# A change to a kernel

A Trainium2 kernel in raw Bass. Each change is traced through the code before it is run; then its result is given, and at the end why.

## The inputs

From the reference program:

~~~python
D_MODEL = 1024
BATCH = 1
SEQ = 256
DEPTH = 2
MEM_LEN = 256
N_MIXERS = 2
N_LAYERS_A = (DEPTH + 1) // 2
N_LAYERS_B = DEPTH // 2
MEM_HEADS = 4
MEM_HEAD_DIM = 128
MEM_W = MEM_HEADS * MEM_HEAD_DIM
CHUNK = 128
A_WIDTH = D_MODEL
A_GROUPS = 8
A_GROUP_DIM = A_WIDTH // A_GROUPS
MLA_HEADS = 8
Q_LORA = 512
KV_LORA = 256
NOPE_DIM = 128
ROPE_DIM = 64
V_DIM = 128
QK_DIM = NOPE_DIM + ROPE_DIM
ROPE_BASE = 10000.0
Q_BLOCK = 128
N_GROUPS = 4
EXPERTS_PER_GROUP = 8
N_EXPERTS = N_GROUPS * EXPERTS_PER_GROUP
TOP_K = 2
EXPERT_FF = 256
TOKEN_BLOCK = 2048
EPS = 1e-6
N_A_LAYERS = (DEPTH + 1) // 2
N_B_LAYERS = DEPTH // 2
HEAD_DIM = 64
ATTN_SCALE = HEAD_DIM ** -0.5
A_DILATED = ((128, 1), (512, 4), (2048, 16))
A_N_GROUPS = 3
A_HEADS_PER_GROUP = D_MODEL // HEAD_DIM
A_HEADS = A_N_GROUPS * A_HEADS_PER_GROUP
A_GROUP_WIDTH = A_HEADS_PER_GROUP * HEAD_DIM
A_IN_COLS = A_N_GROUPS * 3 * A_GROUP_WIDTH
B_HEADS = D_MODEL // HEAD_DIM
B_WIDTH = B_HEADS * HEAD_DIM
def setup_inputs(seed=0):
    out = dict(first_inputs(seed))
    for name, value in second_inputs(seed + 1).items():
        if name != "x":
            out[name + "_2"] = value
    return out
def setup_inputs(seed=0):
    import zlib
    import numpy as np
    out = dict(_drawn_inputs(seed))
    spreads = {}
    factors = {'mem_norm_g': 3.932,
     'mem_qn_g': 2.844,
     'mem_kn_g': 4.848,
     'b_q_norm_g': 5.319,
     'b_kv_norm_g': 2.891,
     'b_qn_g': 3.58,
     'b_kn_g': 3.843,
     'moe_b_group': 5.043,
     'moe_b_expert': 4.476,
     'b_ada_2': 2.771,
     'norm_mix_2': 8.0,
     'norm_ffn_2': 3.989,
     'rel_bias_2': 4.653,
     'a_q_norm_2': 8.0,
     'a_k_norm_2': 8.0,
     'b_f_bias_2': 41.877,
     'b_q_norm_2': 8.0,
     'b_k_norm_2': 8.0,
     'router_group_b_2': 8.0,
     'router_expert_b_2': 8.0}
    for name, (base, spread) in spreads.items():
        noise = np.random.default_rng([zlib.crc32(name.encode()), seed]).standard_normal(out[name].shape)
        drawn = base * np.exp(spread * noise) if base else spread * noise
        out[name] = __import__('jax').numpy.asarray(drawn.astype(out[name].dtype))
    for name, factor in factors.items():
        out[name] = (out[name] * factor).astype(out[name].dtype)
    return out
~~~

## The kernel

This version passes the check below. Parts that the changes do not touch are left out, as marked.

~~~python
from contextlib import ExitStack
import numpy as np
import concourse.bass as bass
from concourse import mybir
F32 = mybir.dt.float32
F32R = mybir.dt.float32r
I32 = mybir.dt.int32
U32 = mybir.dt.uint32
BF16 = mybir.dt.bfloat16
ALU = mybir.AluOpType
ACT = mybir.ActivationFunctionType
X = mybir.AxisListType.X
P = 128
T = 256
TT = T // P
# ... lines 16 to 21 left out
FF = 256
PIECE = 2048
BANK = 512
S2 = 2 * T
# ... lines 26 to 32 stand in the diff
        self.base = 0
    def at(self, n):
        return self.sem, self.base + n
    def passed(self, n):
        self.base += n
# ... lines 38 to 73 left out
        self.sem, self.n = sem, 0
# ... lines 75 to 79 left out
    out, at = [], 0
# ... lines 81 to 85 left out
def build(nc, A, out, stop=99):
    ctx = ExitStack()
    with ctx:
# ... lines 89 to 96 left out
        def sbuf(stack, name, shape, dt=F32):
            uniq[0] += 1
            return stack.enter_context(nc.sbuf_tensor(f"{name}_{uniq[0]}", shape, dt))
# ... lines 100 to 106 left out
        PS = ctx.enter_context(nc.psum_tensor("PS", [P, 8, BANK], F32))
# ... lines 108 to 114 left out
        def expert_pieces(n, aside):
            def gate_up(e):
                return [(e, 0), (e + 1, 0), (e, 1), (e + 1, 1)]
            order = gate_up(0)
            for e in range(0, n, 2):
                if e + 2 < n:
                    order += gate_up(e + 2)
# ... lines 122 to 141 left out
        c_moe0 = experts("moe0", 32, ASIDE[0])
# ... lines 143 to 146 left out
        c_moe1 = experts("moe1", 32, ASIDE[1])
        c_ain2 = weight("a_w_in_2", 8, [512] * 18)
        c_aout2 = weight_amid("a_w_out_2", 8, [512] * 2, [1, 0], 2)
        c_moe2 = experts("moe2", 16, ASIDE[2])
        c_bin2 = weight("b_w_in_2", 8, [512] * 3 + [16] + [512] * 3)
        c_bout2 = weight_amid("b_w_out_2", 8, [512] * 2, [1, 0], 2)
        c_moe3 = experts("moe3", 16, ASIDE[3])
# ... lines 154 to 171 left out
        zero = sbuf(ctx, "zero", [P, BANK], BF16)
# ... lines 173 to 271 left out
        def rms_rows_passed():
            for s, n in ((sq_ready, 1), (ms_ready, 1), (rt_ready, 1), (xn_ready, TT)):
                s.passed(n)
# ... lines 275 to 277 left out
        def norm_to_T(src, gain, shift, dst, keep=None, normed=False):
            with ExitStack() as st:
# ... lines 280 to 284 left out
                def _(act):
                    if not normed:
                        on_act(act)
                    for b in (0, 1):
                        act.wait_ge(*xt_ready.at(b + 1))
                        for k in (2 * b, 2 * b + 1):
                            nc.scalar.activation(dst[:, k, :], PS[:, b, (k % 2) * T:(k % 2 + 1) * T], ACT.Identity,
                                                 scale=gain[:, k:k + 1],
# ... lines 293 to 317 left out
            xt_ready.passed(4)
# ... lines 319 to 328 left out
        def modulation(l, n, halves):
            lo, hi = n
            dlink(nc.vector.tensor_tensor(mod[:, l, lo:hi], ada_out[:, 48 * l + lo:48 * l + hi], col("b_ada_2", hi - lo, 48 * l + lo), ALU.add))
            for w in halves:
                at, name = ((8, "norm_mix_2"), (32, "norm_ffn_2"))[w]
                nc.vector.scalar_tensor_tensor(mod_gain[:, l, w, :], mod[:, l, at:at + 8], 1.0, col(name, 8, 8 * l), ALU.add, ALU.mult)
        def project_rows(srcT, k, first, widths, evac, cut=BANK, ada=None, after=None, aside=None, router=None, gate=None, ada_last=0, shift=None):
# ... lines 336 to 352 left out
            with nc.Block() as block:
# ... lines 354 to 366 left out
                def _(pe):
                    if aside:
                        aside["tensor"](pe)
                    if gate is not None:
                        for j in range(KT):
                            last = nc.tensor.matmul(PS[:, 6 + j // 4, (j % 4) * P:(j % 4 + 1) * P],
                                                    gate[:, j:j + 1].to_broadcast([P, P]), ident[:], start=True, stop=True)
# ... lines 374 to 409 left out
                def _(dve):
                    nonlocal after
                    done = 0
                    if gate is not None:
# ... lines 414 to 417 left out
                    for i, (c, t, o, n, b) in enumerate(units):
# ... lines 419 to 431 left out
                        if i % 2 == 1 or evac.only == "dve":
# ... lines 433 to 436 left out
                            elif sum(ada):
# ... lines 438 to 474 left out
        def project_heads(srcT, first, jobs, aside=None):
            turns = [i for i, job in enumerate(jobs) if job["hd"]]
            with ExitStack() as st:
# ... lines 478 to 494 left out
                def _(pe):
                    def turn(q):
                        pe.wait_ge(*normed.at(q + 1))
                        if q >= 2:
                            pe.wait_ge(*taken_a.at(q - 1))
                            pe.wait_ge(*taken_b.at(q - 1))
                        for b in range(2):
                            for i in range(4):
                                k, t = 2 * b + i // 2, i % 2
                                last = nc.tensor.transpose(PS[:, 4 + 2 * (q % 2) + b, i * P:(i + 1) * P],
                                                           z[:, q % 2, t, k * P:(k + 1) * P], ident[:])
                            last.then_inc(turned.sem, 1)
# ... lines 507 to 586 left out
        def project_heads_split(srcT, first, jobs, splits=3, rows=None, norm=None, side=None, load_last=None):
            turns = [i for i, job in enumerate(jobs) if job["hd"]]
            with ExitStack() as st:
# ... lines 590 to 622 left out
                def _(pe):
                    def turn(q):
                        pe.wait_ge(*normed.at(q + 1))
                        if q >= 2:
                            pe.wait_ge(*taken_a.at(q - 1))
                            pe.wait_ge(*taken_b.at(q - 1))
                        for b in range(2):
                            for i in range(4):
                                k, t = 2 * b + i // 2, i % 2
                                last = nc.tensor.transpose(PS[:, 4 + 2 * (q % 2) + b, i * P:(i + 1) * P],
                                                           z[:, q % 2, t, k * P:(k + 1) * P], ident[:])
                            last.then_inc(turned.sem, 1)
# ... lines 635 to 719 left out
                def _(dve):
                    def low(i, ks):
                        if i >= len(jobs):
                            return
                        if ks[0] == 0:
                            dve.wait_ge(*stream.landed(chunk(i)))
                        w = stream.view(chunk(i), KT)
                        for k in ks:
                            dve.wait_ge(*w_high.at(KT * i + k + 1))
                            nc.vector.tensor_tensor(wk[:, (KT * i + k) % splits, 1, :], w[:, k, :], wk[:, (KT * i + k) % splits, 0, :].bitcast(F32),
                                                    ALU.subtract).then_inc(w_low.sem, 1)
                        if ks[-1] == KT - 1:
                            dve.wait_ge(*w_low.at(KT * i + KT))
                            nc.vector.sem_inc(chunk_used, 1)
# ... lines 734 to 744 left out
                    for i, job in enumerate(jobs):
# ... lines 746 to 758 left out
                        low(i + 1, range(splits + 2, splits + 3))
# ... lines 760 to 763 left out
                        low(i + 1, range(splits + 3, KT))
                        low(i + 2, range(0, splits))
# ... lines 766 to 772 left out
            for s, k in ((h_even, KT // 2), (h_odd, KT // 2), (h_low, KT), (xt_ready, 4 if norm is not None else 0)):
                s.passed(k)
            for s in (w_high, w_low, w_used):
                s.passed(KT * len(jobs))
            for s, k in ((copied, len(jobs)), (turned, 2 * len(turns)), (squared, len(turns)),
                         (mean_ready, len(turns)), (root_ready, len(turns)), (normed, len(turns)), (taken_a, len(turns)), (taken_b, len(turns))):
                s.passed(k)
        def rows_to_T(jobs):
            moved, taken = sig("t_ready"), sig("t_taken")
            banks = [jobs[i:i + 4] for i in range(0, len(jobs), 4)]
            with nc.Block() as block:
                @block.tensor
                def _(pe):
                    for b, group in enumerate(banks):
                        if b >= 8:
                            pe.wait_ge(*taken.at(b - 7))
                        for i, (src, dst, scale) in enumerate(group):
# ... lines 790 to 792 left out
                def empty(eng, b):
                    for i, (src, dst, scale) in enumerate(banks[b]):
                        n = src.shape[1]
                        ps = PS[0:n, b % 8, i * P:(i + 1) * P]
                        if eng is nc.scalar:
                            if scale is None:
                                last = nc.scalar.copy(dst, ps)
                            else:
                                last = nc.scalar.activation(dst, ps, ACT.Copy, scale=scale)
                        elif scale is None:
                            last = nc.vector.tensor_copy(dst, ps)
                        else:
                            last = nc.vector.tensor_scalar(dst, ps, scale, None, ALU.mult)
# ... lines 806 to 819 left out
            moved.passed(len(banks))
            taken.passed(len(banks))
        def attention(heads, causal, key_bias=None, key_loaded=None, row_scale=None):
# ... lines 823 to 829 left out
            with ExitStack() as st:
# ... lines 831 to 838 left out
                def _(pe):
# ... lines 840 to 854 left out
                    def turn(i):
                        pe.wait_ge(*probs_ready.at(i + 1))
                        if i >= 1:
                            pe.wait_ge(*pT_ready.at(i))
                        for y in range(2):
                            for b, (kt, t) in enumerate(blocks):
                                last = nc.tensor.transpose(PS[:, 4 + y, b * P:(b + 1) * P],
                                                           p[:, i % 3, y, at[t] + kt * P:at[t] + (kt + 1) * P], ident[:])
                        last.then_inc(pT_moved.sem, 1)
# ... lines 864 to 880 left out
                    for i in range(n + 3):
                        if i < n:
                            scores(i)
                        if 2 <= i <= n + 1:
                            turn(i - 2)
# ... lines 886 to 923 left out
                def _(act):
                    for i in range(n + 2):
# ... lines 926 to 931 left out
                        if i < n:
# ... lines 933 to 935 left out
                            for t in range(TT):
                                for y in range(2):
                                    dst = p[:, i % 3, y, at[t]:at[t] + width[t]]
                                    src = PS[:, 2 * (i % 2) + y, at[t]:at[t] + width[t]] if key_bias is None else dst
                                    scale = -1.0 if key_bias is not None else 1.0 if row_scale is None else row_scale[:, t, 2 * i + y:2 * i + y + 1]
                                    last = nc.scalar.activation(dst, src, ACT.Exp, scale=scale,
                                                                bias=mx[:, i % 3, 0 if row_scale is None else 3, t, y:y + 1], accum_out=mx[:, i % 3, 1, t, y:y + 1])
                            last.then_inc(exp_ready.sem, 1)
            for s, k in ((scores_ready, n), (max_ready, n), (exp_ready, n), (probs_ready, n), (pT_moved, n), (pT_ready, n),
                         (out_ready, n), (out_taken, n)):
                s.passed(k)
        def dilated_attention(heads, bias, bias_load):
            n = len(heads) // 2
            with ExitStack() as st:
# ... lines 950 to 973 left out
                def _(pe):
# ... lines 975 to 991 left out
                    def turn(i, j):
                        t, y, kt = PIECES[j]
                        c = 6 * i + j
                        if j == 0:
                            pe.wait_ge(*probs_ready[0].at(i + 1))
                            if i >= 1:
                                pe.wait_ge(*out_taken.at(i))
                        if j == 2:
                            pe.wait_ge(*probs_ready[1].at(i + 1))
                        if c >= 2:
                            pe.wait_ge(*pT_ready.at(c - 1))
                        for s in range(3):
                            last = nc.tensor.transpose(PS[:, 6 + c % 2, s * P:(s + 1) * P], logits(i, t, y)[:, s, kt * P:(kt + 1) * P], ident[:])
                        last.then_inc(pT_moved.sem, 1)
# ... lines 1006 to 1015 left out
                    for i in range(n + 1):
                        if i:
                            turn(i - 1, 0)
                            turn(i - 1, 1)
                        if i < n:
                            scores1(i, 0, (0, 1))
                        if i:
                            turn(i - 1, 2)
                            turn(i - 1, 3)
# ... lines 1025 to 1027 left out
                        if i:
                            turn(i - 1, 4)
                            turn(i - 1, 5)
# ... lines 1031 to 1037 left out
                def _(dve):
# ... lines 1039 to 1041 left out
                    def scale(i, t):
# ... lines 1043 to 1053 left out
                    for i in range(n + 1):
                        if i < n:
                            scale(i, 0)
# ... lines 1057 to 1064 left out
                        if i < n:
                            scale(i, 1)
                @block.scalar
                def _(act):
                    def exp(i, t):
                        for y in range(2):
                            act.wait_ge(*logits_ready[t].at(2 * i + y + 1))
                            last = nc.scalar.activation(logits(i, t, y), logits(i, t, y), ACT.Exp, scale=-1.0,
# ... lines 1073 to 1089 left out
            for t in range(TT):
                for s, k in ((scores_ready, (n, 2 * n)[t]), (logits_ready, 2 * n), (exp_ready, n), (probs_ready, n)):
                    s[t].passed(k)
            for s, k in ((pT_moved, 6 * n), (pT_ready, 6 * n), (out_ready, n), (out_taken, n)):
                s.passed(k)
            for b in bias_loaded:
                b.passed(3 * 16 * n)
        def add_rows(gate):
            def evac(eng, c, n, t, ps):
                r = x[:, t, c:c + n]
                if gate is not None:
                    dlink(nc.vector.tensor_tensor(ps, ps, gate[:, c:c + n], ALU.mult))
# ... lines 1102 to 1105 left out
        def far_from_here(name, at, back, program):
            dense_programs[name].append((at, back, nc.cur_bb, [(s, s.base) for s in names.values()], program))
        def place_dense_programs(name, eng):
            for n, (at, back, ahead_of_branch, bases, program) in enumerate(dense_programs[name]):
# ... lines 1110 to 1116 left out
                if n + 1 < len(dense_programs[name]) or back[0] == "r":
                    ENGINES[name].br(back)
        ENGINES = {"tensor": nc.tensor, "scalar": nc.scalar, "vector": nc.vector, "gpsimd": nc.gpsimd}
        def moe(m, first, E, gain, shift, gate, then):
# ... lines 1121 to 1123 left out
            NP = E // 2
            XB = ((0, 1, 2, 3), (4, 5, 6, 7))
            wr, br = router_weights(m)
            with ExitStack() as st:
# ... lines 1128 to 1134 left out
                slot_of = sbuf(st, "slot_of", [P, NP])
# ... lines 1136 to 1149 left out
                hr = sbuf(st, "hidden_rows", [P, 2, 2, FF])
# ... lines 1151 to 1154 left out
                back = sbuf(st, "back", [P, 2, P], F32R)
                slot_w = sbuf(st, "slot_w", [P, 2, 1])
                aside = ASIDE[m]
                first_down = sbuf(st, "first_down", [P, 2, PIECE])
                aside_at = [first_down[:, 0, :], first_down[:, 1, :], hT[:].rearrange("p k t -> p (k t)"), mem_kv[:]][0:aside]
# ... lines 1160 to 1168 stand in the diff
                hid = flat[:, 2048:3072].rearrange("p (b f t) -> p b f t", b=2, f=2)
                cb = flat[:, 3072:4096].rearrange("p (j t) -> p j t", j=4)
                combT = flat[0:E, 4096:4096 + T]
# ... lines 1172 to 1189 left out
                down_ready, picked_ready, back_ready, slot_w_ready = sig("down_ready"), sig("picked_ready"), sig("back_ready"), sig("slot_w_ready")
                y_high, y_low, combined, y_ready = sig("y_high"), sig("y_low"), sig("y_combined"), sig("y_ready")
                y_gated, rows_gated = sig("y_gated"), sig("rows_gated")
# ... lines 1193 to 1217 left out
                def _(sp):
# ... lines 1219 to 1224 left out
                    if then == "store":
                        for n in range(2 * TT):
                            c, t = n // TT, n % TT
                            sp.wait_ge(*x_added.at(n + 1))
                            nc.sync.dma_start(out[:, t, c * BANK:(c + 1) * BANK], x[:, t, c * BANK:(c + 1) * BANK]).then_inc(out_stored.sem, 16)
                        sp.wait_ge(*out_stored.at(16 * 2 * TT))
                @block.gpsimd
                def _(pool):
                    def padded(t):
                        return xsT[:].rearrange("p k t s -> p k (t s)")[:, :, t * HALF:S2 + 2 * HALF]
                    def first_windows(starts):
                        pool.wait_ge(*tail_zeroed.at(1))
                        for h in range(2):
                            ks = slice(4 * h, 4 * h + 4)
# ... lines 1239 to 1264 left out
                    for i in range(1, NP):
# ... lines 1266 to 1277 left out
                def _(pe):
# ... lines 1279 to 1292 left out
                    if gate is not None:
                        for k in range(KT):
                            last = nc.tensor.matmul(PS[:, 6 + k // 4, (k % 4) * P:(k % 4 + 1) * P],
                                                    gate[:, k:k + 1].to_broadcast([P, P]), ident[:], start=True, stop=True)
                        last.then_inc(gate_made.sem, 1)
                    keep_busy(3, 18 if gate is None else 3)
# ... lines 1299 to 1303 left out
                    for h in range(2):
                        for t in range(TT):
# ... lines 1306 to 1308 left out
                            elif t == 1 and gate is not None:
# ... lines 1310 to 1316 left out
                    def rows_by_half(bank, columns):
                        for j, column in enumerate(columns):
                            for t in range(TT):
                                last = nc.tensor.matmul(PS[t * WIN:(t + 1) * WIN, bank, j * P:(j + 1) * P],
                                                        sc[:, column, t:t + 1].to_broadcast([P, WIN]), ident[:], start=True, stop=True)
# ... lines 1322 to 1341 left out
                    def down_all(e):
# ... lines 1343 to 1345 left out
                        for f2 in range(2):
                            for t in range(TT):
                                for c in range(2):
                                    last = nc.tensor.matmul(PS[:, 2 * t + c, :], hid[:, e % 2, f2, t * P:(t + 1) * P],
                                                            wd[:, f2, c * BANK:(c + 1) * BANK], start=False,
                                                            stop=e == E - 1 and f2 == 1, skip_group_check=True)
                        last.then_inc(dense_down.sem, 1)
                    def gate_up(i, half_of_k):
                        for y in range(2):
                            pe.wait_ge(*stream.landed(piece(2 * i + y, half_of_k)))
                        if i == 0 and half_of_k == 1:
                            pe.wait_ge(*win_ready.at(8))
                        if half_of_k == 0:
                            pe.wait_ge(*win_ready.at(4 * (i + 1) + (4 if i else 0)))
                            if i >= 2:
                                pe.wait_ge(*turn_taken.at(i - 1))
                        for k in range(4 * half_of_k, 4 * half_of_k + 4):
                            for q in range(4):
                                lanes = slice(q * HALF, (q + 1) * HALF)
                                last = nc.tensor.matmul(PS[lanes, 4 + i % 2, :].rearrange("p (g f) -> p g f", g=2),
                                                        xf[:, i % 2, k, lanes], gate_up_weights(2 * i + q % 2, k),
                                                        start=k == 0, stop=k == KT - 1)
                        last.then_inc((half_ready, z_ready)[half_of_k].sem, 1)
                    def turn(i):
                        pe.wait_ge(*hid_ready.at(i + 1))
# ... lines 1371 to 1383 stand in the diff
                                    last = nc.tensor.matmul(PS[lanes, 6 + c, :], hs[:, i % 2, f2, lanes],
                                                            down_weights(2 * i + q % 2)[:, f2, c * BANK:(c + 1) * BANK], start=f2 == 0, stop=f2 == 1)
                            last.then_inc(down_ready.sem, 1)
                    def combine(i):
                        if i == 0:
                            pe.wait_ge(*rank_rows_taken.at(1))
# ... lines 1390 to 1395 stand in the diff
                                    lanes = slice(t * WIN, (t + 1) * WIN)
                                    last = nc.tensor.matmul(PS[:, 2 * t + c, :], back[lanes, i % 2, :], yk(i, h, c)[lanes],
                                                            start=i == 0 and h == 0, stop=i == NP - 1 and h == 1, skip_group_check=True)
                            if i == NP - 1:
                                last.then_inc(y_ready.sem, 1)
                            elif c == 1:
                                last.then_inc(combined.sem, 1)
                    pe.wait_ge(*table_ready.at(1))
                    def every_token(pe):
# ... lines 1405 to 1423 left out
                        for b in range(4):
                            pe.wait_ge(*xt_taken.at(4 + b + 1))
                            nc.tensor.matmul(PS[:, b, :], zero[:, 0:P], zero[:], start=True, stop=False, skip_group_check=True)
# ... lines 1427 to 1433 left out
                        nc.tensor.sem_inc(half_ready.sem, NP)
                        nc.tensor.sem_inc(z_ready.sem, NP)
                        nc.tensor.sem_inc(turned.sem, NP)
                        nc.tensor.sem_inc(down_ready.sem, 2 * NP)
                        nc.tensor.sem_inc(combined.sem, NP - 1)
                        pe.wait_ge(*dense_down.at(E))
                        nc.tensor.sem_inc(y_ready.sem, 2)
                    far_from_here("tensor", f"many_{m}", block.end_bb, every_token)
                    nc.tensor.br_cond(fits(nc.tensor) > 0, on_true=f"few_{m}", on_false=f"many_{m}")
                    nc.switch_bb(f"few_{m}")
# ... lines 1444 to 1461 stand in the diff
                    nc.tensor.sem_inc(gate_ready.sem, E)
                    nc.tensor.sem_inc(rs_rows.sem, 1)
                    nc.tensor.sem_inc(ct_ready.sem, 1)
# ... lines 1465 to 1469 left out
                def _(act):
# ... lines 1471 to 1476 left out
                    for t in range(TT):
                        nc.scalar.activation(xn_split[:, 0, t], x[:, t, :], ACT.Copy, scale=rs[:, t:t + 1]).then_inc(xn_high.sem, 1)
                    if gate is not None:
# ... lines 1480 to 1485 left out
                    for h in range(2):
                        for t in range(TT):
                            b = 2 * h
                            act.wait_ge(*xs_ready.at(4 * h + 2 * t + 1))
                            for k in (2 * b, 2 * b + 1):
                                last = nc.scalar.activation(xsT[:, k, t, 0:T], PS[:, XB[t][b], (k % 2) * T:(k % 2 + 1) * T], ACT.Identity,
                                                            scale=gain[:, k:k + 1], bias=shift[:, k:k + 1] if shift is not None else 0.0)
# ... lines 1493 to 1499 left out
                    def every_token(act):
                        take_ranks_and_weights(act)
                        act.wait_ge(*ct_ready.at(1))
                        nc.scalar.copy(combT, PS[0:E, 4, 0:T]).then_inc(ct_sb.sem, 1)
                        for e in range(E):
                            act.wait_ge(*gate_ready.at(e + 1))
                            if e >= 2:
                                act.wait_ge(*hid_ready.at(e - 1))
                            nc.scalar.activation(sg[:, e % 2, :], PS[:, 4 + e % 2, :], ACT.Silu).then_inc(silu_ready.sem, 1)
                        nc.scalar.sem_inc(y_high.sem, 2 * NP)
                    far_from_here("scalar", f"every_silu_{m}", f"rejoin_act_{m}", every_token)
                    before_branch = nc.cur_bb
                    nc.scalar.br_cond(fits(nc.scalar) > 0, on_true=f"silu_{m}", on_false=f"every_silu_{m}")
                    nc.switch_bb(f"silu_{m}", parent=before_branch)
                    def high(i):
                        for c in range(2):
                            act.wait_ge(*down_ready.at(2 * i + c + 1))
                            if c == 1 and 2 * i + 1 >= aside:
                                nc.scalar.sem_inc(chunk_used, 2 if 2 * i >= aside else 1)
                            if c == 0:
# ... lines 1520 to 1526 stand in the diff
                                nc.scalar.copy(yk(i, 0, c), gated[:, c, :]).then_inc(y_high.sem, 1)
                    nc.scalar.sem_inc(ct_sb.sem, 1)
                    nc.scalar.activation(stat[:, 2, 30:31], ones_f[:, 0:1], ACT.Silu)
                    take_ranks_and_weights(act)
                    for i in range(NP):
# ... lines 1532 to 1535 left out
                        nc.scalar.activation(hr[:, i % 2, 0, :], PS[:, 4 + i % 2, 0:FF], ACT.Silu).then_inc(silu_ready.sem, 1)
                        if i:
                            high(i - 1)
                    high(NP - 1)
                    nc.scalar.sem_inc(silu_ready.sem, E - NP)
# ... lines 1541 to 1544 left out
                    if then == "norm":
                        for n in range(2 * TT):
                            c, t = n // TT, n % TT
                            act.wait_ge(*x_added.at(n + 1))
                            nc.scalar.activation(junk[:, 0:BANK], x[:, t, c * BANK:(c + 1) * BANK], ACT.Square, accum_out=stat[:, 0, n:n + 1]).then_inc(sq_ready.sem, 1)
# ... lines 1550 to 1553 left out
                        nc.scalar.activation(x_normed[:, 1, :], x[:, 1, :], ACT.Copy, scale=rs[:, 1:2])
# ... lines 1555 to 1558 left out
                def _(dve):
# ... lines 1560 to 1651 left out
                    for q in range(4):
                        lanes = slice(q * HALF, (q + 1) * HALF)
                        of = slice(q // 2 * E + q % 2, (q // 2 + 1) * E, 2)
                        nc.vector.tensor_scalar(w2[lanes, 0, 0:NP], tot[lanes, 0, of], col("lane")[lanes], None, ALU.is_gt).then_inc(lanes_ready.sem, 1)
                    for q in range(4):
                        lanes = slice(q * HALF, (q + 1) * HALF)
                        of = slice(q // 2 * E + q % 2, (q // 2 + 1) * E, 2)
                        dve.wait_ge(*lanes_ready.at(q + 1))
                        nc.vector.scalar_tensor_tensor(slot_of[lanes], tot[lanes, 1, of], col("lane_next")[lanes], w2[lanes, 0, 0:NP], ALU.add, ALU.mult).then_inc(lanes_ready.sem, 1)
                    dve.wait_ge(*table_ready.at(1))
                    def every_token(dve):
# ... lines 1663 to 1691 left out
                        dve.wait_ge(*dense_down.at(E))
                        nc.vector.sem_inc(chunk_used, 3 * E - aside - dense_used(E - 3))
                        nc.vector.sem_inc(turn_taken.sem, NP)
                        nc.vector.sem_inc(picked_ready.sem, NP)
                        nc.vector.sem_inc(back_ready.sem, NP)
                        nc.vector.sem_inc(slot_w_ready.sem, NP)
                        nc.vector.sem_inc(y_low.sem, 2 * NP)
                        if gate is not None:
                            nc.vector.sem_inc(y_gated.sem, 2 * NP)
                            for t in range(TT):
                                ps = PS[:, 2 * t:2 * t + 2, :].rearrange("p b n -> p (b n)")
                                nc.vector.tensor_tensor(ps, ps, grow[:], ALU.mult).then_inc(rows_gated.sem, 1)
                    far_from_here("vector", f"every_product_{m}", f"rejoin_dve_{m}", every_token)
# ... lines 1705 to 1707 left out
                    def hidden(i):
                        dve.wait_ge(*silu_ready.at(i + 1))
                        nc.vector.tensor_tensor(hr[:, i % 2, 1, :], PS[:, 4 + i % 2, FF:2 * FF], hr[:, i % 2, 0, :], ALU.mult).then_inc(hid_ready.sem, 1)
                    def take_turned(i):
                        dve.wait_ge(*turned.at(i + 1))
                        nc.vector.tensor_copy(hs[:, i % 2].rearrange("p f s -> p (f s)"), PS[:, 4 + i % 2, 0:FF]).then_inc(turn_taken.sem, 1)
                    def slots(i):
                        if i == 0:
                            dve.wait_ge(*lanes_ready.at(8))
                            dve.wait_ge(*rank_rows_taken.at(1))
                            dve.wait_ge(*weight_rows_taken.at(1))
                        nc.vector.tensor_scalar(picked[:], ranks, slot_of[:, i:i + 1], None, ALU.is_equal).then_inc(picked_ready.sem, 1)
                        dve.wait_ge(*picked_ready.at(i + 1))
                        nc.vector.tensor_tensor_reduce(weighed[:], picked[:], weights, 1.0, 0.0, ALU.mult, ALU.add,
                                                       slot_w[:, i % 2, :]).then_inc(slot_w_ready.sem, 1)
                        if i >= 2:
                            dve.wait_ge(*combined.at(i - 1))
                        nc.vector.tensor_tensor(back[:, i % 2, :], picked[:, 0:P], picked[:, P:2 * P], ALU.add).then_inc(back_ready.sem, 1)
                    def gate_rows(i, c):
                        if gate is None:
                            return
                        dve.wait_ge(*down_ready.at(2 * i + c + 1))
                        dve.wait_ge(*slot_w_ready.at(i + 1))
                        nc.vector.scalar_tensor_tensor(gated[:, c, :], PS[:, 6 + c, :], slot_w[:, i % 2, :], grow[:, c * BANK:(c + 1) * BANK],
                                                       ALU.mult, ALU.mult).then_inc(y_gated.sem, 1)
                    def low(i, c):
                        dve.wait_ge(*y_high.at(2 * i + c + 1))
                        high = yk(i, 0, c).bitcast(F32)
                        if gate is None:
                            nc.vector.scalar_tensor_tensor(yk(i, 1, c), PS[:, 6 + c, :], slot_w[:, i % 2, :], high,
                                                           ALU.mult, ALU.subtract).then_inc(y_low.sem, 1)
# ... lines 1739 to 1762 stand in the diff
                    nc.vector.sem_inc(c_ready.sem, 1)
                    nc.vector.sem_inc(comb_parts.sem, 2)
                    nc.vector.sem_inc(up_taken.sem, E)
# ... lines 1766 to 1770 left out
                    if gate is not None:
                        dve.wait_ge(*rows_gated.at(TT))
                    for c in range(2):
                        dve.wait_ge(*y_ready.at(c + 1))
                        for t in range(TT):
                            r = x[:, t, c * BANK:(c + 1) * BANK]
# ... lines 1777 to 1788 left out
                        nc.vector.br(block.end_bb)
                        place_dense_programs("vector", dve)
                for s in (gate_ready, up_ready, silu_ready, hid_ready, up_taken, dense_down):
                    s.passed(E)
                for s in (half_ready, z_ready, turned, turn_taken, picked_ready, back_ready, slot_w_ready):
                    s.passed(NP)
                for s in (down_ready, y_high, y_low):
                    s.passed(2 * NP)
                win_ready.passed(4 * NP + 4)
                norms = 2 if then == "norm" else 1
                for s, k in ((xt_ready, 8), (xt_taken, 8), (sq_ready, TT + (2 * TT if then == "norm" else 0)), (ms_ready, norms), (rt_ready, norms),
                             (rs_ready, norms), (xn_high, TT), (xn_low, TT), (gate_made, gate is not None), (gate_taken, gate is not None),
                             (r_ready, 1), (c_ready, 1), (comb_parts, 2), (rank_made, 1), (rank_rows, 1), (exp_in, 2), (exp_out, 2), (picks_ready, 1),
                             (rank_ready, 1), (gather_ready, TT), (xs_ready, KT), (xs_taken_act, KT // 2), (xs_taken_dve, KT // 2),
                             (weight_made, 1), (weight_rows, 1), (weight_rows_taken, 1), (rank_rows_taken, 1), (offsets_made, 1), (windows_known, 1), (table_ready, 1), (tail_zeroed, 1), (lanes_ready, 8), (rs_rows, 1), (h_scaled, KT), (h_shifted, KT),
                             (ct_ready, 1), (ct_sb, 1), (c_stored, 16), (y_ready, 2), (x_added, 2 * TT), (combined, NP - 1), (y_gated, 2 * NP if gate is not None else 0), (rows_gated, TT if gate is not None else 0), (down_loaded, 16 * aside), (out_stored, 16 * 2 * TT if then == "store" else 0)):
                    s.passed(int(k))
                for s in cb_loaded:
                    s.passed(16 * (E // 4))
# ... lines 1808 to 1846 left out
        def memory_keys():
            with ExitStack() as st:
# ... lines 1849 to 1855 left out
                MEM, ROWS, KEY = slice(0, 2), slice(2, 4), slice(16, 24)
# ... lines 1857 to 1903 left out
                def _(act):
# ... lines 1905 to 1912 left out
                    for b in range(2):
                        act.wait_ge(*turned.at(b + 1))
                        for k in (2 * b, 2 * b + 1):
                            nc.scalar.activation(hT[:, k, :], PS[:, b, (k % 2) * T:(k % 2 + 1) * T], ACT.Copy, scale=gain[:, k:k + 1]).then_inc(taken_act.sem, 1)
# ... lines 1917 to 1925 left out
                    for t in range(TT):
# ... lines 1927 to 1929 left out
                        last = nc.scalar.activation(z[:, t, :], PS[:, 4 + t, :], ACT.Copy, scale=stat[:, 3, t:t + 1])
# ... lines 1931 to 1937 left out
                    nc.scalar.activation(mv[:, 0, :], PS[:, 6, :], ACT.Copy, scale=stat[:, 3, 0:1])
# ... lines 1939 to 1942 left out
                    nc.scalar.activation(mv[:, 1, :], PS[:, 7, :], ACT.Copy, scale=stat[:, 3, 1:2])
                    gain = col("norm1_g", 8, 0)
                    for b in range(2):
                        act.wait_ge(*x_turned.at(b + 1))
                        for k in (2 * b, 2 * b + 1):
                            nc.scalar.activation(hT[:, k, :], PS[:, X_BANKS[b], (k % 2) * T:(k % 2 + 1) * T], ACT.Copy, scale=gain[:, k:k + 1])
# ... lines 1949 to 1980 left out
            for s, n in ((turned, 4), (taken_act, 5), (taken_dve, 5), (summed, 2), (meant, 2), (rooted, 2), (factor, 2), (product, 4), (copied, 1), (squared, 1),
                         (key_mean, 1), (key_root, 1), (normed, 1), (x_normed0, TT), (keys_turned, 2), (x_turned, 4)):
                s.passed(n)
        memory_keys()
        start.close()
        class MemoryPart:
# ... lines 1987 to 2000 left out
            def passed(self):
                for s in (self.q_ready, self.q_taken, self.squared, self.scores_ready, self.bias_ready, self.exp_ready, self.probs_ready,
                          self.turned, self.pT_ready, self.out_ready, self.out_taken):
                    s.passed(2)
                for s in (self.sums_ready, self.mean_ready, self.root_ready, self.factor_ready):
                    s.passed(1)
# ... lines 2007 to 2047 left out
            def act_queries(self, act, i):
                act.wait_ge(*self.q_ready.at(i + 1))
                ps = PS[:, 4 + i, :].rearrange("p (h t) -> p h t", h=2)
                nc.scalar.activation(self.qT[:, 2 * i:2 * i + 2, :], ps, ACT.Copy, scale=mem_gain[:, self.layer, 1:2]).then_inc(self.q_taken.sem, 1)
# ... lines 2052 to 2055 left out
            def act_exp(self, act, i):
                act.wait_ge(*self.bias_ready.at(i + 1))
                for y in range(2):
                    for t in range(TT):
                        last = nc.scalar.activation(self.p[:, i, y, t * T:(t + 1) * T], self.banks(i)[:, y, t * T:(t + 1) * T], ACT.Exp,
                                                    scale=self.f[:, 2, 2 * i + y, t:t + 1], bias=self.mx[:, i, 1, y, t:t + 1],
# ... lines 2062 to 2104 left out
        if stop >= 1:
            with ExitStack() as st:
# ... lines 2107 to 2133 left out
                def _(pe):
                    def gate(i):
# ... lines 2136 to 2154 left out
                    gate(0)
                    gate(1)
                    memory.pe_sums(pe)
                    gate(2)
                    memory.pe_scores(pe, 0)
                    memory.pe_scores(pe, 1)
                    gate(3)
# ... lines 2162 to 2187 left out
                def _(act):
                    def gate(i):
# ... lines 2190 to 2193 left out
                    for c in range(2):
                        for t in range(TT):
                            act.wait_ge(*v_ready.at(2 * c + t + 1))
                            nc.scalar.activation(v[:, t, c * BANK:(c + 1) * BANK], PS[:, 2 * c + t, :], ACT.Gelu).then_inc(v_taken.sem, 1)
# ... lines 2198 to 2203 left out
                    gate(0)
                    gate(1)
# ... lines 2206 to 2284 left out
        if stop >= 3:
            with ExitStack() as st:
# ... lines 2287 to 2293 left out
                with ExitStack() as s2:
# ... lines 2295 to 2329 left out
                    def _(pe):
# ... lines 2331 to 2379 left out
                        def turn(first, rows, per_bank):
                            for b in range(per_bank):
                                begin(first + b)
                                for j in range(2):
                                    for t in range(TT):
                                        last = nc.tensor.transpose(bank(first + b)[:, (2 * j + t) * P:(2 * j + t + 1) * P], rows(2 * b + j, t), ident[:])
                                last.then_inc(unit_ready.sem, 1)
# ... lines 2387 to 2415 left out
                    def _(act):
# ... lines 2417 to 2421 left out
                        def take_q(t):
                            for o in range(3):
                                n = Q + 3 * t + o
                                act.wait_ge(*unit_ready.at(n + 1))
                                nc.scalar.copy(q[:, t].rearrange("p h d -> p (h d)")[:, o * BANK:(o + 1) * BANK], bank(n)).then_inc(taken_act.sem, 1)
# ... lines 2427 to 2441 left out
                        for n in range(Z, ZT):
# ... lines 2443 to 2445 left out
                            nc.scalar.activation(z[:, t, 512 * c:512 * c + w], bank(n)[:, 0:w], ACT.Copy, scale=rs[:, t:t + 1]).then_inc(taken_act.sem, 1)
# ... lines 2447 to 2478 left out
                        for n in range(QN, 33):
                            if by_act[n]:
                                act.wait_ge(*unit_ready.at(n + 1))
                                if n < QR:
                                    nc.scalar.activation(columns_of(n), bank(n), ACT.Copy, scale=qg[:, 1:2]).then_inc(taken_act.sem, 1)
# ... lines 2484 to 2637 left out
        if stop >= 8:
            with ExitStack() as st:
# ... lines 2640 to 2650 left out
                class ForgetSums:
# ... lines 2652 to 2655 left out
                    def passed(self):
                        for s, k in ((self.made, 1), (self.magnitude, 1), (self.log, 1), (self.sums, 1), (self.stored, 16)):
                            s.passed(k)
# ... lines 2659 to 2704 left out
def kernel(**inputs):
# ... lines 2706 to 2710 left out
        parts, at = [], 0
# ... lines 2712 to 2738 left out
    for m in range(4):
# ... lines 2740 to 2742 left out
        E = wg.shape[0]
# ... lines 2744 to 2768 left out
    col_at, at = {}, 0
# ... lines 2770 to 2797 left out
~~~

## The check

Each version is built for the chip and then run in the instruction-level simulator with its race detector on. The run must end, and the outputs must be finite and agree with the reference within bounds. A version can fail by a data race, a semaphore race, a deadlock, NaN or inf, wrong values, a read of memory that it has not written, or a refusal by the build. The simulator fills memory that was never written with NaN and refuses most reads of bytes that still belong to an earlier tile. The race detector takes semaphore waits and drains, with what follows from them, as order. Queue order serves between TensorE's matmuls and transposes, except in the row-tile case below; on another engine it does not order a compute instruction's write after an earlier compute instruction's read, whatever the distance. It also counts as data races, when nothing orders them, two engines on one PSUM bank and 32-partition quadrant, reads included; two matmuls from different row tiles of one tiling mode into one bank and quadrant; and two Pool instructions in which different Q7 cores both read or both write the same 16 partitions, the cores being counted from each operand's start partition. A wait on an engine's compute instruction covers its earlier compute instructions. Most reads of SBUF or PSUM bytes last written under another tensor's name are refused, padding included.

## Change 1, to the kernel above

~~~diff
--- before.py
+++ after.py
@@ -26,7 +26,7 @@
 HALF = 32
 WIN = 2 * HALF
 LIMIT = HALF
-ASIDE = (3, 4, 2, 2)
+ASIDE = (3, 4, 3, 3)
 class Signal:
     def __init__(self, sem):
         self.sem = sem
@@ -1160,9 +1160,10 @@
                 h_again = spare[:, 2 * T:2 * T + KT * T].rearrange("p (k t) -> p k t", k=KT)
                 down_loaded = sig("first_down_loaded")
                 rs = stat[:, 3, 0:TT]
+                gated = sbuf(st, "gated_rows", [P, 2, BANK]) if gate is not None else None
+                last_rows = gated[:, 1, :] if gate is not None else hr[:, NP % 2].rearrange("p j f -> p (j f)")
                 def yk(i, part, c):
                     return xn_split[:, i % 2, part, c * BANK:(c + 1) * BANK]
-                gated = sbuf(st, "gated_rows", [P, 2, BANK]) if gate is not None else None
                 flat = xsT[:].rearrange("p k t s -> p (k t s)")
                 sg = flat[:, 0:1024].rearrange("p (b n) -> p b n", b=2)
                 up = flat[:, 1024:2048].rearrange("p (b n) -> p b n", b=2)
@@ -1371,13 +1372,13 @@
                         for f2 in range(2):
                             last = nc.tensor.transpose(PS[:, 4 + i % 2, f2 * P:(f2 + 1) * P], hr[:, i % 2, 1, f2 * P:(f2 + 1) * P], ident[:])
                         last.then_inc(turned.sem, 1)
-                    def down(i):
+                    def down(i, halves=(0, 1)):
                         for y in range(2):
                             pe.wait_ge(*down_landed(2 * i + y))
                         pe.wait_ge(*turn_taken.at(i + 1))
-                        for c in range(2):
+                        for c in halves:
                             if i:
-                                pe.wait_ge(*y_low.at(2 * (i - 1) + c + 1))
+                                pe.wait_ge(*(y_low if gate is None else y_gated).at(2 * (i - 1) + c + 1))
                             for f2 in range(2):
                                 for q in range(4):
                                     lanes = slice(q * HALF, (q + 1) * HALF)
@@ -1390,6 +1391,14 @@
                             pe.wait_ge(*weight_rows_taken.at(1))
                         pe.wait_ge(*back_ready.at(i + 1))
                         for c in range(2):
+                            if i == NP - 1 and c == 1:
+                                pe.wait_ge(*(y_high if gate is None else y_gated).at(2 * NP))
+                                for t in range(TT):
+                                    lanes = slice(t * WIN, (t + 1) * WIN)
+                                    last = nc.tensor.matmul(PS[:, 2 * t + c, :], back[lanes, i % 2, :].bitcast(F32), last_rows[lanes],
+                                                            start=False, stop=True, skip_group_check=True)
+                                last.then_inc(y_ready.sem, 1)
+                                continue
                             pe.wait_ge(*y_low.at(2 * i + c + 1))
                             for h in range(2):
                                 for t in range(TT):
@@ -1444,18 +1453,20 @@
                     gate_up(0, 0)
                     ranks_and_weights()
                     gate_up(0, 1)
-                    for i in range(NP):
-                        if i + 1 < NP:
-                            gate_up(i + 1, 0)
+                    for i in range(NP - 1):
+                        gate_up(i + 1, 0)
                         turn(i)
-                        if i + 1 < NP:
-                            if i:
-                                combine(i - 1)
-                            gate_up(i + 1, 1)
+                        if i:
+                            combine(i - 1)
+                        gate_up(i + 1, 1)
+                        if i + 2 < NP:
                             down(i)
                         else:
-                            down(i)
-                            combine(i - 1)
+                            down(i, (0,))
+                            turn(i + 1)
+                            down(i, (1,))
+                    down(NP - 1)
+                    combine(NP - 2)
                     combine(NP - 1)
                     nc.tensor.sem_inc(dense_down.sem, E)
                     nc.tensor.sem_inc(up_ready.sem, E)
@@ -1520,7 +1531,10 @@
                                 act.wait_ge(*slot_w_ready.at(i + 1))
                                 if i >= 2:
                                     act.wait_ge(*combined.at(i - 1))
-                            if gate is None:
+                            if i == NP - 1 and c == 1:
+                                if gate is None:
+                                    nc.scalar.activation(last_rows, PS[:, 6 + c, :], ACT.Copy, scale=slot_w[:, i % 2, :]).then_inc(y_high.sem, 1)
+                            elif gate is None:
                                 nc.scalar.activation(yk(i, 0, c), PS[:, 6 + c, :], ACT.Copy, scale=slot_w[:, i % 2, :]).then_inc(y_high.sem, 1)
                             else:
                                 act.wait_ge(*y_gated.at(2 * i + c + 1))
@@ -1739,24 +1753,25 @@
                         else:
                             nc.vector.tensor_tensor(yk(i, 1, c), gated[:, c, :], high, ALU.subtract).then_inc(y_low.sem, 1)
                     slots(0)
-                    for i in range(NP):
+                    for i in range(NP - 1):
                         if i:
                             gate_rows(i - 1, 0)
                         hidden(i)
                         if i:
                             gate_rows(i - 1, 1)
                             low(i - 1, 0)
-                        if i and i + 1 < NP:
                             low(i - 1, 1)
                         take_turned(i)
-                        if i + 1 == NP:
-                            low(i - 1, 1)
-                        else:
-                            slots(i + 1)
+                        slots(i + 1)
+                    hidden(NP - 1)
+                    gate_rows(NP - 2, 0)
+                    take_turned(NP - 1)
+                    low(NP - 2, 0)
+                    gate_rows(NP - 2, 1)
+                    low(NP - 2, 1)
                     gate_rows(NP - 1, 0)
                     low(NP - 1, 0)
                     gate_rows(NP - 1, 1)
-                    low(NP - 1, 1)
                     if gate is not None:
                         nc.vector.sem_inc(rows_gated.sem, TT)
                     nc.vector.sem_inc(hid_ready.sem, E - NP)
~~~

### Trace

1. The hunks, in order.
 - `ASIDE` goes from (3, 4, 2, 2) to (3, 4, 3, 3): one more early down piece for m = 2 and 3, placed at `aside_at[2]`, which is `hT`.
 - `gated` is allocated earlier. `last_rows` is new: `gated[:, 1, :]` with a gate, otherwise `hr[:, NP % 2]` flattened.
 - `down` gains `halves`; with a gate it waits on `y_gated` instead of `y_low` (banks 6 and 7).
 - `combine` treats i = NP-1, c = 1 apart: one plain fp32 product per t into banks 1 and 3, with waits on `y_high` or `y_gated`.
 - The PE loop ends at NP-2, with the tail split.
 - ACT `high`: the last c = 1 writes `last_rows`, or does nothing with a gate.
 - The DVE loop is re-ordered, and `low(NP - 1, 1)` is gone.

2. ASIDE. `high` gives back `2 if 2 * i >= aside else 1` when `2 * i + 1 >= aside`. With aside = 3: i = 0 gives none, i = 1 gives 1, i = 2 gives 2, so E-3 = 13 pieces for E = 16. That form already serves m = 0 with 3. `aside_at` has four entries, so [0:3] is legal. The loads into `hT` for m = 2 and 3 and the last readers of `hT` before them are in lines left out; nothing printed settles that order.

3. `gated` and `last_rows`. The allocation only moves, so the size is unchanged. `hr` is [P, 2, 2, 256] F32, so `hr[:, NP % 2]` flattens to [P, 512], one `BANK`. NP is 16 or 8, so without a gate `last_rows` is `hr[:, 0]`. Its last earlier users are pair NP-2: the silu and product write it, and `turn(NP - 2)` reads part 1. ACT writes it only after `down_ready.at(2 * NP)`, an increment on PE after that transpose and after the DVE products that it waited for. Pair NP-1 uses `hr[:, 1]`. No race here.

4. Operands of the new product. `back[...].bitcast(F32)` and `last_rows` are both 4-byte SBUF operands, 64 lanes each, with 128 stationary and 512 moving columns. The output is one bank. The Trainium skill's PSUM page limits an output to one bank, which holds. Row tiles 0 and 64 write banks 1 and 3 respectively (2t + 1), so two row tiles do not share a bank. `start=False` continues the groups opened earlier. The value, gated or slot-weighted rows in fp32, replaces the high-plus-low pair, so the sum is the same quantity.

5. `down` with a gate: does releasing on `y_gated` free bank 6 + c too early? In that case `low` subtracts from `gated[:, c, :]` and ACT copies `gated[:, c, :]`, so `gate_rows` is the only PSUM reader. Closed by `nc.vector.tensor_tensor(yk(i, 1, c), gated[:, c, :], high, ALU.subtract)`.

6. Is `gated[:, c]` rewritten while `low` of the pair before still reads it? In the loop, `low(i-1, *)` comes before `take_turned(i)`, whose `turn_taken` is awaited by `down(i)`, whose `down_ready` is awaited by `gate_rows(i, c)`. That orders it.
 At the tail, DVE runs `take_turned(NP-1)`, `low(NP-2,0)`, `gate_rows(NP-2,1)`, `low(NP-2,1)`, `gate_rows(NP-1,0)`. `low(NP-2,1)` waits on `y_high`, which ACT posts after `y_gated` from `gate_rows(NP-2,1)`, a later DVE instruction than `low(NP-2,0)`; the read is covered. `gate_rows(NP-1,1)` is covered likewise through the `y_high` wait of `low(NP-1,0)`. The ACT reads are covered by the same `y_high` waits.

7. The tail order, first call. PE: `gate_up(NP-1,0)`, `turn(NP-2)`, `combine(NP-3)`, `gate_up(NP-1,1)`, `down(NP-2,(0,))`, `turn(NP-1)`, `down(NP-2,(1,))`, `down(NP-1)`, two combines. `turn(NP-1)` needs `hidden(NP-1)`, which DVE issues first after its loop and which needs only silu NP. With a gate, `gate_rows(NP-2,0)` needs the c = 0 half, already issued. `take_turned(NP-1)` needs `turn(NP-1)`, which does not wait for the c = 1 half. `down(NP-1)` then needs the release of pair NP-2, which DVE does next. Bank 4 + (NP-1) % 2 is written by `turn(NP-1)` only after `hid_ready` of NP, hence after the product read it. No cycle within the first call.

8. Count of `y_low` on the few branch. Before: `low(i-1,0)` and `low(i-1,1)` for i = 1..NP-1, then `low(NP-1,0)` and `low(NP-1,1)`: 2·NP. After: the loop covers pairs 0..NP-3, the tail gives `low(NP-2,0)`, `low(NP-2,1)`, `low(NP-1,0)`: 2·NP-1. For m = 0 that is 31 rather than 32. The end of `moe` still says `for s in (down_ready, y_high, y_low): s.passed(2 * NP)`, so `base` rises by 32. Could an unprinted line make up the difference? The left-out lines are the same in both versions, and before the change the printed increments already made exactly 2·NP. The dense branch still adds `sem_inc(y_low.sem, 2 * NP)`, so there the count stays right.

9. Count of `y_high`. Without a gate the `last_rows` write increments it, so 2·NP. With a gate the last c = 1 falls into a branch that issues nothing, so 2·NP-1 against `passed(2 * NP)`: a second shortage, in any gated call. `combined`, `y_ready` (2), `y_gated` and `down_ready` keep their totals.

10. Effect in the following call. `Signal.passed` does `self.base += n`, `at(n)` gives `self.base + n`, and `far_from_here` keeps `s.base` for each name, so the semaphores run on across calls. Suppose m = 0 took the few branch: in m = 1 (E = 32, NP = 16) `y_low` stands at base-1.
 PE at i = 0 does `gate_up(1,0)`, `turn(0)`, `gate_up(1,1)`, `down(0)`; DVE later performs `low(0,0)` and `low(0,1)`, bringing the semaphore to base+1.
 PE at i = 1 does `gate_up(2,0)`, `turn(1)`, `combine(0)`. `combine(0)` at c = 1 waits on `y_low.at(2)` = base+2. The next increment is `low(1,0)`, which needs `y_high` of pair 1, hence `down_ready` from `down(1)`. `down(1)` stands behind `combine(0)` on PE. The three engines stop for ever.

11. Could the run avoid this? It could if every call before the last takes the dense branch, chosen by `fits`. The choice depends on the routed counts, which the printed lines do not fix; 512 picks over 32 experts average 16, and the change reworks the few branch. A shared semaphore one short also cannot be repaired by a later dense call, whose waits would start from the same shortage.

12. Weighing. The operands, banks and re-use of `gated` and `hr` close. The `hT` load under the new `ASIDE` is not visible. The missing `y_low` increment against `passed(2 * NP)` halts the next call on every schedule once a few-branch call has run, and the gated `y_high` shortage would add another. Forecast: the first call finishes, then the second expert block hangs at `combine(0)`.

Verdict before the run: it deadlocks (chance of passing: 6 in 100).

### Result

The version deadlocked.

~~~text
DeadlockException: Deadlock detected!
simulate(): machine quiescent with 25 timeline(s) still parked — deadlock:
  core 0 I-22726: parked on SemWait { wait: SyncWait { sync_type: semaphore, id: 209, ant_name: Some("gate_up_ready"), wait_mode: sem_ge_imm, wait_value: Some(19), wait_reg: None }, receive_overhead_ns: 8 }
  core 0 I-5012: parked on SemWait { wait: SyncWait { sync_type: semaphore, id: 103, ant_name: Some("chunk_used"), wait_mode: sem_ge_imm, wait_value: Some(130), wait_reg: None }, receive_overhead_ns: 0 }
  core 0 I-6456: parked on SemWait { wait: SyncWait { sync_type: semaphore, id: 217, ant_name: Some("y_low"), wait_mode: sem_ge_imm, wait_value: Some(34), wait_reg: None }, receive_overhead_ns: 29 }
  core 0 I-7563: parked on SemWait { wait: SyncWait { sync_type: semaphore, id: 209, ant_name: Some("gate_up_ready"), wait_mode: sem_ge_imm, wait_value: Some(19), wait_reg: None }, receive_overhead_ns: 4 }
  core 0 I-7900: parked on SemWait { wait: SyncWait { sync_type: semaphore, id: 218, ant_name: Some("y_combined"), wait_mode: sem_ge_imm, wait_value: Some(16), wait_reg: None }, receive_overhead_ns: 7 }
[cut]
~~~

## Trying a fix

Steps 8 and 10 found it: `y_low` awaited at 34 is base 32 plus 2, but only 31 + 2 = 33 arrive. Step 9's gated `y_high` has the same slip. Both totals must match on both branches; lowering the counts adds no increment that could fire early.

~~~diff
--- before.py
+++ after.py
@@ -1518,5 +1518,5 @@
                                 act.wait_ge(*hid_ready.at(e - 1))
                             nc.scalar.activation(sg[:, e % 2, :], PS[:, 4 + e % 2, :], ACT.Silu).then_inc(silu_ready.sem, 1)
-                        nc.scalar.sem_inc(y_high.sem, 2 * NP)
+                        nc.scalar.sem_inc(y_high.sem, 2 * NP - (1 if gate is not None else 0))
                     far_from_here("scalar", f"every_silu_{m}", f"rejoin_act_{m}", every_token)
                     before_branch = nc.cur_bb
@@ -1710,5 +1710,5 @@
                         nc.vector.sem_inc(back_ready.sem, NP)
                         nc.vector.sem_inc(slot_w_ready.sem, NP)
-                        nc.vector.sem_inc(y_low.sem, 2 * NP)
+                        nc.vector.sem_inc(y_low.sem, 2 * NP - 1)
                         if gate is not None:
                             nc.vector.sem_inc(y_gated.sem, 2 * NP)
@@ -1808,6 +1808,7 @@
                 for s in (half_ready, z_ready, turned, turn_taken, picked_ready, back_ready, slot_w_ready):
                     s.passed(NP)
-                for s in (down_ready, y_high, y_low):
-                    s.passed(2 * NP)
+                down_ready.passed(2 * NP)
+                y_high.passed(2 * NP - (1 if gate is not None else 0))
+                y_low.passed(2 * NP - 1)
                 win_ready.passed(4 * NP + 4)
                 norms = 2 if then == "norm" else 1
~~~

Both branches now add exactly what `passed` books, so `combine(0)` of the next call waits for a count that `low(0, 1)` supplies. The highest printed waits, 2·NP-1 on `y_low` and on the gated `y_high`, are still reached. No storage is added. The remaining risks are a left-out wait for the old total and the loads into `hT` under the new `ASIDE`, which the deadlock could have hidden. Chance of passing: 80 in 100.

The patched version passed the check.

The run confirms that the lowered counts end the deadlock and that no second fault shows in the simulator; the patched version was not run on a chip. The patch cures the fault: it adds no wait and gives up no part of the change. The `y_high` lines were not tried alone, so the run does not prove them separately. The forecast's doubts about left-out waits and the `hT` loads are answered for this check only. The printed lines show no further place to mend.

## Why change 1 failed

The rule comes from the code: what a call adds to a semaphore must equal what `passed` adds to its base, on whichever branch it takes. Before the change, `low(NP - 1, 1)` made up the last `y_low` increment, and the last c = 1 copy in `high` did so for `y_high` with a gate.

A chip would hang too (not run): the Trainium skill's page on debugging hangs lists an unsatisfiable set of semaphore waits as a cause.

The trace in hindsight. Steps 8 and 10 decided it. Recounted numbers hold: 13 pieces, banks 1 and 3, 512/32 = 16. Step 9's "in any gated call" is too wide: on the dense branch `nc.scalar.sem_inc(y_high.sem, 2 * NP)` still matched `passed`, so only a gated call on the few branch fell short. Step 11's "whose waits would start from the same shortage" and step 12's "halts the next call on every schedule" rest on left-out dense lines when that call is dense; the printed ones show no `y_low` wait. The result settles that m = 0 took the few branch, likely without a gate: the wait on `y_combined` at 16 (15 + 1) fits `slots(2)` on DVE, which comes after `low(0, 1)`, so DVE had got past its `y_high` waits there. The run of the patched version closes step 2's `hT` doubt for the simulator only.

To carry over. When a change removes or skips an instruction that increments a semaphore carried across calls, recount its increments on each branch, gated and ungated, against the amount given to `passed`.
